# A change to a kernel

A Trainium2 kernel in raw Bass. Each change is traced through the code before it is run; then its result is given, and at the end why.

## The inputs

From the reference program:

~~~python
D_MODEL = 1024
BATCH = 1
SEQ = 256
DEPTH = 1
N_MEM = 256
DA_HEADS = 4
DA_HEAD_DIM = 64
DA_V_DIM = 2 * DA_HEAD_DIM
DA_WIDTH = DA_HEADS * 2 * DA_HEAD_DIM
ROPE_THETA = 10000.0
Q_BLOCK = 128
SSM_WIDTH = 512
SSM_GROUP = 16
SSM_GROUPS = SSM_WIDTH // SSM_GROUP
SSM_STATE = 64
X_HEADS = 4
X_HEAD_DIM = D_MODEL // X_HEADS
N_EXPERTS = 32
TOP_K = 4
D_FF = D_MODEL
SWIGLU_LIMIT = 7.0
SWIGLU_ALPHA = 1.702
MOE_BLOCK = 256
EPS = 1e-6
IN_WIDTH = 3 * DA_WIDTH + SSM_WIDTH + 2 * D_MODEL
IN_SPLITS = (DA_WIDTH, 2 * DA_WIDTH, 3 * DA_WIDTH, 3 * DA_WIDTH + SSM_WIDTH, 3 * DA_WIDTH + SSM_WIDTH + D_MODEL)
kernel_name = 'hybrid_diffattn_s5_moe_encoder_layer'
~~~

The reference program's inputs, by name, type and shape:

~~~text
x: float32 [1, 256, 1024]
mem: float32 [1, 256, 1024]
norm_mix_g: float32 [1, 1024]
w_in: float32 [1, 1024, 4096]
lambda_q1: float32 [1, 64]
lambda_k1: float32 [1, 64]
lambda_q2: float32 [1, 64]
lambda_k2: float32 [1, 64]
subln_g: float32 [1, 128]
ssm_a_re: float32 [1, 2, 32, 64]
ssm_a_im: float32 [1, 2, 32, 64]
ssm_log_dt: float32 [1, 2, 32]
ssm_b_re: float32 [1, 2, 32, 64, 16]
ssm_b_im: float32 [1, 2, 32, 64, 16]
ssm_c_re: float32 [1, 2, 32, 16, 64]
ssm_c_im: float32 [1, 2, 32, 16, 64]
ssm_d: float32 [1, 512]
w_glu: float32 [1, 512, 1024]
w_branch_attn: float32 [1, 512, 1024]
w_branch_ssm: float32 [1, 512, 1024]
w_mix_out: float32 [1, 1024, 1024]
norm_cross_g: float32 [1, 1024]
norm_mem_g: float32 [1, 1024]
w_xq: float32 [1, 1024, 1024]
w_xkv: float32 [1, 1024, 2048]
w_xo: float32 [1, 1024, 1024]
norm_ffn_g: float32 [1, 1024]
w_router: float32 [1, 1024, 32]
b_router: float32 [1, 32]
w_e1: float32 [1, 32, 1024, 2048]
b_e1: float32 [1, 32, 2048]
w_e2: float32 [1, 32, 1024, 1024]
b_e2: float32 [1, 32, 1024]
norm_final_g: float32 [1024]
~~~

## The kernel

This version passes the check below. Parts that the changes do not touch are left out, as marked.

~~~python
from contextlib import ExitStack
import concourse.bass as bass
from concourse import mybir
F32 = mybir.dt.float32
I32 = mybir.dt.int32
ALU = mybir.AluOpType
ACT = mybir.ActivationFunctionType
AX = mybir.AxisListType
P = 128
D = 1024
L = 256
KD = D // P
NT = L // P
HEADS = 4
DH = 64
WA = 512
G, NS, HG = 32, 64, 16
TC = 8
NC = L // TC
NE, TOPK = 32, 4
SLOTS = 64
EXTRA = (L * TOPK - 1) // SLOTS
MAXB = (L + SLOTS - 1) // SLOTS
EPS = 1e-6
LAMBDA_INIT = 0.2
TWO_PI = 6.283185307179586
PI_A, PI_B, PI_C = 6.28125, 0.0019350051879882812, 3.0199159819567e-07
ROUND = 12582912.0
# ... lines 29 to 34 stand in the diff
C_BLK = C_ONE + P
C_M16 = C_BLK + P
C_IOTA = C_M16 + HG
C_COS = C_IOTA + 64
C_SIN = C_COS + NT * 32
C_TRI = C_SIN + NT * 32
C_END = C_TRI + NE
# ... lines 42 to 58 left out
def build(nc, T, out):
    ctx = ExitStack()
    with ctx:
        def sb(name, cols, parts=P, dt=F32):
            return ctx.enter_context(nc.sbuf_tensor(name, [parts, cols], dt))
        def sem(name):
            return ctx.enter_context(nc.semaphore(name))
        ring = sb("ring", 8 * 2048 + 8 * 1024)
        w1 = ring[:, 0:16384].rearrange("p (k n) -> p k n", k=KD)
# ... lines 68 to 81 left out
        braw = ring[:, 17408:18432].rearrange("p (c g h) -> p c g h", c=2, g=G)
        y4 = ring[:, 11264:12288].rearrange("p (t a h) -> p t a h", t=TC, a=8)
        prep = ring[0:G, 8192:16384]
        stage = sb("stage", STAGE * 2048)
# ... lines 86 to 90 left out
        h3 = hres[:, :].rearrange("p (t n) -> p t n", t=NT)
        hnt = sb("hnt", KD * L)
        hnT = hnt[:, :].rearrange("p (k l) -> p k l", k=KD)
        a1 = sb("a1", 2048)
        a2 = sb("a2", 2048)
        t1, t2, t3 = sb("t1", 2048), sb("t2", 2048), sb("t3", 2048)
# ... lines 97 to 100 left out
        usb = a2[:, 0:1024].rearrange("p (t n) -> p t n", t=NT)
# ... lines 102 to 110 left out
        on = t1[:, 1024:2048].rearrange("p (t h e) -> p t h e", t=NT, h=HEADS)
# ... lines 112 to 115 left out
        big = sb("big", 1024 + 4 * HG)
# ... lines 117 to 119 left out
        uT_ = sb("uT_", 1024)
        uT = uT_[:, :].rearrange("p (a n) -> p a n", a=8)
        ct_ = sb("ct_", 1024)
        ct = ct_[:, :].rearrange("p (c j n) -> p c j n", c=2, j=4)
        wi_ = sb("wi_", 1024)
# ... lines 125 to 131 left out
        st = sb("st", 64)
        lamb = sb("lamb", 4 * DH)
        lam8 = sb("lam8", 2 * 2 * 2 * G)
        sm = sb("sm", 3 * NT * 4 + 8)
        idx = sb("idx", NE + EXTRA + 2, dt=I32)
        pt = [ctx.enter_context(nc.psum_tensor(f"pt{i}", [P, 1024], F32)) for i in range(4)]
# ... lines 138 to 157 stand in the diff
        m_w1u = sem("w1_chunks_consumed"); m_w2u = sem("w2_pairs_consumed"); m_st = sem("scatter_transposed")
        m_gs = sem("scatter_ready"); m_g2 = sem("gate_clamped"); m_sig = sem("gate_sigmoid"); m_act = sem("hidden_ready")
        m_at = sem("hidden_turned"); m_hT = sem("hidden_turned_ready"); m_y = sem("y_ready"); m_v = sem("block_dve_step")
        m_sc = sem("scattered")
        cols = {"u": ("w_in", 3 * WA), "q": ("w_in", 0), "k": ("w_in", WA), "v": ("w_in", 2 * WA)}
        SLABS = [(n, *cols[n], D) for n in "uqkv"]
        for n, w, c0, rows, count in (("ga", "w_in", 4 * WA, D, 2), ("gs", "w_in", 6 * WA, D, 2), ("mk", "w_xkv", 0, D, 2),
                                      ("mv", "w_xkv", D, D, 2), ("ba", "w_branch_attn", 0, WA, 2), ("gl", "w_glu", 0, WA, 2),
                                      ("bs", "w_branch_ssm", 0, WA, 2), ("mx", "w_mix_out", 0, D, 2),
                                      ("xq", "w_xq", 0, D, 2), ("xo", "w_xo", 0, D, 2)):
# ... lines 168 to 170 left out
        SLOT_USES = [(i, w, r, c) for i, (_, w, c, rows) in enumerate(SLABS) for r in range(0, rows, WA)]
        SLAB_END = {n: sum(u[0] <= i for u in SLOT_USES) for n, i in SLAB_NO.items()}
        def slab_done(eng, name):
# ... lines 174 to 182 stand in the diff
            else:
                src = w2_dram[bass.ds(e, 1), :, 2 * kk:2 * kk + 2, :].rearrange("a p k n -> p (a k) n")
            eng.dma_start(w2[:, 2 * kk:2 * kk + 2, :], src).then_inc(s_w2[kk], 16)
# ... lines 186 to 201 stand in the diff
        posn = part(6144, NT * NE).rearrange("p (t e) -> p t e", t=NT)
        gate = part(6208, NT * NE).rearrange("p (t e) -> p t e", t=NT)
        lg = part(6272, NT * NE).rearrange("p (t e) -> p t e", t=NT)
        msk = part(6336, NT * NE).rearrange("p (t e) -> p t e", t=NT)
        offs = part(6400, NE + EXTRA + 1)
        pse = part(6464, 2 * NT).rearrange("p (a t) -> p a t", a=2)
        top8 = part(6472, NT * 8).rearrange("p (t e) -> p t e", t=NT)
        rep = part(6488, NT * NE).rearrange("p (t e) -> p t e", t=NT)
        ovf = part(6552, 2 * EXTRA + 1)
        gT = part(6656, L)
        wr = uT_[:, 0:KD * NE].rearrange("p (k e) -> p k e", k=KD)
        nbx = part(7168, 2)[0:NE]
        blk = part(7176, 2 * EXTRA + 1)[0:NE]
        p2 = a1[:, :].rearrange("p (h t l) -> p h t l", h=HEADS, t=NT)
        p2T = t3[:, :].rearrange("p (h k l) -> p h k l", h=HEADS, k=NT)
        glu_flat = big[:, 0:1024]
        hnT_flat = hnt[:, :]
        gfin = t1[:, 0:D]
# ... lines 220 to 226 stand in the diff
                sp.dma_start(h3[:, t], T["x"][0, P * t:P * (t + 1)]).then_inc(s_x[t], 16)
            sp.dma_start(con[:, :], T["consts"]).then_inc(s_con, 16)
            for i, n in enumerate(("norm_mix_g", "norm_mem_g", "norm_cross_g", "norm_ffn_g")):
                sp.dma_start(graw[i * KD:(i + 1) * KD], T[n].rearrange("a (k p) -> (a k) p", p=P)).then_inc(s_gain, 16)
            for i, (slab, w, r, c) in enumerate(SLOT_USES):
                if i >= STAGE:
                    sp.wait_ge(s_used, i - STAGE + 1)
                src = T[w][0, r:r + WA, c:c + WA].rearrange("(k p) n -> p k n", p=P)
                sp.dma_start(slot[i % STAGE], src).then_inc(s_slot[i % STAGE], 16)
                if i + 1 == SLAB_END["xq1"]:
                    sp.wait_ge(S["ytp"], 1)
                    for k in range(KD):
# ... lines 239 to 259 stand in the diff
            sp.wait_ge(s_out, 16 * NT)
        @block.gpsimd
        def _(pool):
            steps = [0]
            def link(ins):
                steps[0] += 1
                ins.then_inc(s_p, 1)
                pool.wait_ge(s_p, steps[0])
# ... lines 268 to 270 left out
            pool.dma_start(are, T["ssm_a_re"].rearrange("a d g p -> g (a d) p")).then_inc(s_small, 16)
            pool.dma_start(aim, T["ssm_a_im"].rearrange("a d g p -> g (a d) p")).then_inc(s_small, 16)
            pool.dma_start(ldt, T["ssm_log_dt"].rearrange("a d g -> g (a d)"),
                           allow_slow_non_contiguous=True).then_inc(s_small, 16)
            pool.wait_ge(S["graw"], 1)
            for c, n in enumerate(("ssm_c_re", "ssm_c_im")):
# ... lines 277 to 291 stand in the diff
            cn = ct[:, 1].rearrange("p j (a h) -> p (j a) h", h=HG)
            for t in range(TC):
                lr = wpow[:, 0, t, :].unsqueeze(2).to_broadcast([P, G, HG])
# ... lines 295 to 305 left out
            pool.dma_start(mn, T["mem"].rearrange("a (t p) n -> p (a t) n", p=P)).then_inc(s_mem, 16)
# ... lines 307 to 314 left out
            pool.dma_start(gffn, T["norm_ffn_g"].broadcast_to([P, D])).then_inc(s_gf, 16)
            pool.dma_start(wr, T["w_router"].rearrange("a (k p) e -> p (a k) e", p=P)).then_inc(s_rt, 16)
            pool.wait_ge(S["xop"], 2)
# ... lines 318 to 325 stand in the diff
            for t in range(NT):
                pool.tensor_tensor(xn[:, t], xn[:, t], gffn, ALU.mult).then_inc(S["hn3"], 1)
        @block.tensor
        def _(pe):
# ... lines 330 to 348 left out
            def natural(slab, u, xT, *who):
                ws = weights(slab)
                take(u, *who)
                for t in range(NT):
                    for k in range(4 * len(ws)):
                        last = pe.matmul(pt[u][:, 512 * t:512 * t + 512], xT[:, k, t * P:(t + 1) * P],
                                         ws[k // 4][:, k % 4, :], start=(k == 0), stop=(k == 4 * len(ws) - 1))
                        if t == NT - 1 and k % 4 == 3:
                            last.then_inc(s_used, 1)
# ... lines 358 to 380 left out
            def natural_tile(ws, t, u, xT, done, halfway=None, between=None):
                take(u, (done, t + 1))
                for n in range(2):
                    if n == 1 and between:
                        between()
                    for k in range(KD):
# ... lines 387 to 392 left out
                        if t == NT - 1 and k % 4 == 3:
                            last.then_inc(s_used, 1)
                        elif k == KD - 1 and n == 1:
                            last.then_inc(S["tile0"], 1)
            def flipped_tile(ws, t, u, m0, xT):
                for m in range(4):
                    for k in range(KD):
# ... lines 400 to 404 left out
                        if t == NT - 1 and m == 3 and k % 4 == 3:
                            last.then_inc(s_used, 1)
# ... lines 407 to 413 left out
            natural("u", PA, hnT, ("usb", 1))
            natural("q", PB, hnT, ("rope", 1))
            pe.wait_ge(S["tabsrc"], 1)
            take(PC, ("taba", 1))
            for c in range(2):
                for t in range(TC):
                    turn(pt[PC][:, (c * TC + t) * G:(c * TC + t + 1) * G], pw[:, c, t, :])
# ... lines 421 to 432 stand in the diff
            take(PC, ("uta", 1))
            for a in range(8):
                last = turn(pt[PC][:, P * a:P * (a + 1)], u5[:, a])
            last.then_inc(S["utp"], 1)
            flipped("ga0", PA, hnT, ("gates", 1))
            for n, src, u in ((1, qn, PD), (2, kn, PC)):
# ... lines 439 to 444 left out
            def scores(h):
# ... lines 446 to 451 left out
                last.then_inc(S["scp"], 1)
            def turn_probs(h):
                pe.wait_ge(S["pwv"], h + 1)
# ... lines 455 to 458 left out
                last.then_inc(S["wtp"], 1)
            def values(h):
                pe.wait_ge(S["wta"], h + 1)
# ... lines 462 to 590 left out
            for i, u in enumerate((PC, PD)):
# ... lines 592 to 598 left out
                last.then_inc(S["xtp"], 1)
            pe.wait_ge(S["mva"], 2)
            for i, u in enumerate((PA, PB)):
# ... lines 602 to 610 left out
                last.then_inc(S["xop"], 1)
# ... lines 612 to 615 left out
            def route(t):
                pe.wait_ge(S["tokv"], 7 + t)
                take(PB, ("lgv", t + 1))
                for k in range(KD):
# ... lines 620 to 626 stand in the diff
            pe.wait_ge(S["msk"], NT)
            take(PD, ("rkv", 1))
            up = con[:, C_UP:C_UP + P]
            pe.matmul(pt[PD][:, 0:NE], up, msk[:, 0, :], start=True, stop=True)
            pe.matmul(pt[PD][:, NE:2 * NE], ones, msk[:, 0, :], start=True, stop=False)
            pe.matmul(pt[PD][:, NE:2 * NE], up, msk[:, 1, :], start=False, stop=True)
# ... lines 633 to 646 left out
            def turn_block():
                for c in range(4):
                    last = turn(pt[PD][:, P * c:P * (c + 1)], xgn[:, P * c:P * (c + 1)])
                last.then_inc(m_xt, 1)
            def scatter(stop, tiles=range(NT)):
                for t in tiles:
                    for n in range(2):
                        last = pe.matmul(pt[(PA, PB)[t]][:, 512 * n:512 * (n + 1)], gsc[:, n, t], ysb, start=False, stop=stop)
                return last
# ... lines 656 to 662 stand in the diff
                        pe.matmul(acc, ident, h3[:, t, 512 * n:512 * (n + 1)], start=True, stop=False)
                        last = pe.matmul(acc, gT[:, P * t:P * (t + 1)], be2[:, 512 * n:512 * (n + 1)], start=False, stop=False)
                return last
# ... lines 666 to 669 left out
            pe.matmul(pt[PD][0:NE, 513:514], con[0:NE, C_TRI:C_TRI + NE], nbx[:, 0:1], start=True, stop=True).then_inc(S["cup"], 1)
            pe.wait_ge(m_xn, 1)
            turn_block()
# ... lines 673 to 690 stand in the diff
                pe.wait_ge(m_selw, it + 1)
                if not first:
                    pe.wait_ge(m_y, it)
                for n in range(2):
                    for t in range(NT):
                        last = turn(pt[PD][:, 512 + P * (NT * n + t):512 + P * (NT * n + t + 1)],
                                    selw[:, t, SLOTS * (1 - n):SLOTS * (3 - n)])
                last.then_inc(m_st, 1)
                if first:
                    start_output().then_inc(m_sc, 1)
                else:
                    pe.wait_ge(m_gs, it)
                    scatter(False).then_inc(m_sc, 1)
                pe.wait_ge(m_act, it + 1)
                for c in range(4):
                    last = turn(pt[PC][:, P * c:P * (c + 1)], hact[:, P * c:P * (c + 1)])
                last.then_inc(m_at, 1)
                pe.wait_ge(m_xn, it + 2)
                turn_block()
                pe.wait_ge(m_hT, it + 1)
                pe.wait_ge(m_gs, it + 1)
                for k in range(KD):
                    if k % 2 == 0:
                        pe.wait_ge(s_w2[k // 2], 16 * (it + 1))
                    for n in range(2):
                        last = pe.matmul(pt[PD][SLOTS * n:SLOTS * (n + 1), 512:1024], hT[:, k % 4, k // 4],
# ... lines 717 to 731 stand in the diff
                scatter(True, (t,)).then_inc(S["accd"], 1)
        @block.scalar
        def _(act):
            def square(src, scratch, col):
                act.activation(scratch, src, ACT.Square, accum_out=st[:, col:col + 1]).then_inc(S["sumsq"], 1)
            def root(src, dst, n, width, count=None):
                if count is not None:
                    act.wait_ge(S["sumsq"], count)
                act.activation(st[:, dst:dst + n], st[:, src:src + n], ACT.Sqrt, scale=1.0 / width,
                               bias=st[:, 60:61]).then_inc(S["root"], 1)
            def copy(dst, src):
                return act.activation(dst, src, ACT.Copy)
            def unit(u, pat=None, **kw):
                return pt[u][:, :] if pat is None else pt[u][:, :].rearrange(pat, **kw)
            act.wait_ge(S["epsv"], 1)
# ... lines 747 to 752 left out
            act.activation(prep[:, 258:260], prep[:, 256:258], ACT.Exp).then_inc(S["dtl"], 1)
            act.wait_ge(S["lamx"], 1)
            act.activation(st[:, 43:45], st[:, 41:43], ACT.Exp).then_inc(S["laml"], 1)
            act.wait_ge(S["mag"], 1)
            act.activation(prep[:, 640:768], prep[:, 384:512], ACT.Exp)
            act.wait_ge(S["red"], 1)
            act.activation(prep[:, 1024:1152], prep[:, 896:1024], ACT.Sin)
            act.activation(prep[:, 1280:1408], prep[:, 1152:1280], ACT.Sin).then_inc(S["trig"], 1)
            slab_done(act, "u")
            copy(usb, unit(PA, "p (t n) -> p t n", t=NT)).then_inc(S["usb"], 1)
            act.wait_ge(S["usb"], 1)
            for t in range(NT):
                for j in range(4):
                    act.dma_start(u4[32 * j + 16 * t:32 * j + 16 * t + 16], usb[:, t, P * j:P * (j + 1)]).then_inc(s_u4, 16)
# ... lines 767 to 773 stand in the diff
            copy(u5, u4.rearrange("p t (a h) -> p a t h", a=8)).then_inc(S["u4r"], 1)
            slab_done(act, "v")
            copy(vn, unit(PB, "p (t n) -> p t n", t=NT)).then_inc(S["vev"], 1)
            act.wait_ge(S["utp"], 1)
            copy(uT_[:, :], unit(PC)).then_inc(S["uta"], 1)
            slab_done(act, "ga0")
            act.wait_ge(S["tabp"], 1)
            copy(a1[:, 0:1024], unit(PA)).then_inc(S["gates"], 1)
            act.wait_ge(S["qkp"], 1)
            copy(t2[:, 1024:2048], unit(PD)).then_inc(S["qka"], 1)
# ... lines 784 to 786 left out
            copy(big[DH:P, 0:1024], pt[PC][DH:P, :]).then_inc(S["qka"], 1)
            def exps(h):
                act.wait_ge(S["smx"], h + 1)
                if h:
                    act.wait_ge(S["wtp"], h)
                for c in range(2):
                    for t in range(NT):
                        i = 2 * c + t
                        act.activation(prob[:, c, t], pt[PD][:, 512 * c + L * t:512 * c + L * (t + 1)], ACT.Exp,
                                       bias=sm[:, i:i + 1], scale=DH ** -0.5, accum_out=sm[:, 8 + i:9 + i]).then_inc(S["pex"], 1)
            def copy_probs(h):
                act.wait_ge(S["wtp"], h + 1)
                if h >= 2:
                    act.wait_ge(S["pvp"], h - 1)
                copy(wT[:, h % 2], pt[PC][:, 0:512].rearrange("p (k l) -> p k l", k=NT)).then_inc(S["wta"], 1)
            exps(0)
            slab_done(act, "ga1")
            copy(a1[:, 1024:2048], unit(PB)).then_inc(S["gates"], 1)
# ... lines 805 to 807 left out
            copy(a2[:, 0:1024], unit(PB)).then_inc(S["gates"], 1)
# ... lines 809 to 834 left out
            for i, u in enumerate((PB, PD)):
                act.wait_ge(S["ztp"], i + 1)
                for c in range(2):
                    src = pt[u][0:NS, :].rearrange("p (a c j k) -> p c k j a", a=4, c=2, j=4)[:, c]
                    dst = zst[0:NS, :, c, :].rearrange("p k (j a) -> p k j a", j=4)[:, :, :, 4 * i:4 * i + 4]
# ... lines 840 to 850 left out
            for c in range(2):
                copy(enter[0:NS, c, :, 1:NC], xst[0:NS, 0:NC - 1, c, :].rearrange("p k g -> p g k")).then_inc(S["enta"], 1)
            slab_done(act, "mv0")
            copy(mvn[:, :, 0:512], unit(PB, "p (t n) -> p t n", t=NT)).then_inc(S["mva"], 1)
# ... lines 855 to 857 left out
            copy(mvn[:, :, 512:1024], unit(PC, "p (t n) -> p t n", t=NT)).then_inc(S["mva"], 1)
# ... lines 859 to 869 left out
            for i, u in enumerate((PC, PD)):
                slab_done(act, f"xq{i}")
                copy(a2[:, 1024 * i:1024 * (i + 1)], unit(u)).then_inc(S["xqa"], 1)
# ... lines 873 to 880 left out
            for i, u in enumerate((PC, PD)):
                act.wait_ge(S["xtp"], i + 1)
                copy(t3[:, 1024 * i:1024 * (i + 1)], unit(u)).then_inc(S["xta"], 1)
            for i, u in enumerate((PA, PB)):
                act.wait_ge(S["xop"], i + 1)
                copy(hnt[:, 1024 * i:1024 * (i + 1)], unit(u)).then_inc(S["xoa"], 1)
# ... lines 887 to 893 stand in the diff
                act.activation(gate[:, t, :], lg[:, t, :], ACT.Exp, bias=pse[:, 0, t:t + 1]).then_inc(S["lex"], 1)
            act.wait_ge(S["gdp"], 1)
            copy(gT[0:NE], pt[PA][0:NE, 0:L]).then_inc(S["gda"], 1)
            def block_of(it):
                act.wait_ge(m_g2, it + 1)
# ... lines 899 to 907 stand in the diff
                block_of(e)
            act.wait_ge(S["ovi"], 1)
            n_extra = act.value_load(idx[0:1, NE + EXTRA + 1:NE + EXTRA + 2], min_val=0, max_val=EXTRA)
            with act.If(n_extra > 0):
                with act.Fori(0, EXTRA) as j:
                    with act.If(n_extra > j):
                        block_of(NE + j)
# ... lines 915 to 921 stand in the diff
            steps = [0]
            def link(ins):
                steps[0] += 1
                ins.then_inc(s_v, 1)
                dve.wait_ge(s_v, steps[0])
            def bc(x, shape):
                return x.to_broadcast(shape)
            def normed(norm, src, dst):
                col = 4 * norm
                dve.wait_ge(S["root"], (1, 2)[norm])
                link(dve.reciprocal(st[:, col + 2:col + 2 + NT], st[:, col + 2:col + 2 + NT]))
                for t in range(NT):
                    dve.tensor_scalar(dst[:, t], src[:, t], st[:, col + 2 + t:col + 3 + t], None, ALU.mult).then_inc(S["normed"], 1)
# ... lines 935 to 939 left out
            def residual_tile(t, u, done):
                if t == 0:
                    dve.wait_ge(S["tile0"], {"mh": 1, "xh": 2}[done])
                else:
                    slab_done(dve, {"mh": "mx1", "xh": "xo1"}[done])
                dve.tensor_tensor(h3[:, t], h3[:, t], pt[u][:, :], ALU.add).then_inc(S[done], 1)
                dve.wait_ge(S[done], t + 1)
            def norm_tile(norm, t):
                col = 4 * norm + 2 + t
                dve.wait_ge(S["root"], 3 + 2 * (norm - 2) + t + 1)
                link(dve.reciprocal(st[:, col:col + 1], st[:, col:col + 1]))
                dve.tensor_scalar(xn[:, t], h3[:, t], st[:, col:col + 1], None, ALU.mult).then_inc(S["normed"], 1)
# ... lines 952 to 956 left out
            dve.memset(st[:, 60:61], EPS).then_inc(S["epsv"], 1)
            normed(0, h3, xn)
            dve.wait_ge(S["graw"], 1)
# ... lines 960 to 966 stand in the diff
                                                st[:, 41 + i:42 + i])
            last.then_inc(S["lamx"], 1)
            are, aim, dt = prep[:, 0:128], prep[:, 128:256], prep[:, 258:260]
            ad, th, mag, kk, red, sn, ab, cs = (prep[:, 384 + 128 * i:512 + 128 * i] for i in range(8))
            d2 = lambda x: x.rearrange("p (d m) -> p d m", d=2)
            dve.wait_ge(s_small, 48)
            dve.wait_ge(S["dtl"], 1)
            dtb = dt.unsqueeze(2).to_broadcast([G, 2, NS])
            dve.tensor_tensor(d2(ad), d2(are), dtb, ALU.mult).then_inc(S["mag"], 1)
# ... lines 976 to 983 left out
            dve.tensor_scalar(ab, ab, TWO_PI / 4, None, ALU.add).then_inc(S["red"], 1)
            dve.wait_ge(S["trig"], 1)
# ... lines 986 to 1017 left out
            last.then_inc(S["tabsrc"], 1)
# ... lines 1019 to 1038 left out
            dve.memset(big[0:DH, 0:1024], 0.0)
            dve.memset(t3[DH:P, 0:1024], 0.0).then_inc(S["kz"], 1)
            dve.wait_ge(S["taba"], 1)
            for c in range(2):
                dve.tensor_copy(ipow[0:NS, c, 0:7], wpow[0:NS, c, 6::-1])
# ... lines 1044 to 1050 stand in the diff
            link(dve.tensor_tensor(bbar[:, 0], tmp_v, bbar[:, 0], ALU.subtract))
            link(dve.tensor_tensor(tmp_v, braw[:, 1], cfr, ALU.mult))
            link(dve.tensor_tensor(bbar[:, 1], braw[:, 0], cfi, ALU.mult))
            link(dve.tensor_tensor(bbar[:, 1], tmp_v, bbar[:, 1], ALU.add))
            link(dve.memset(ring[:, 20480:22528], 0.0))
            for c in range(2):
                dve.tensor_copy(bsplit[0:NS, c, :, 1], bbar[0:NS, c])
                last = dve.tensor_copy(bsplit[NS:P, c, :, 0], bbar[NS:P, c])
            last.then_inc(S["bspl"], 1)
            l8 = lam8[:, 0:128].rearrange("p (f c g) -> p f c g", f=2, c=2)
            for lo, hi, t in ((0, NS, TC - 1), (NS, P, 0)):
                dve.tensor_copy(l8[lo:hi, 0, 0], wpow[lo:hi, 0, t])
                dve.tensor_copy(l8[lo:hi, 1, 1], wpow[lo:hi, 0, t])
# ... lines 1064 to 1070 stand in the diff
            def row_max(h):
                dve.wait_ge(S["scp"], h + 1)
                link(dve.tensor_reduce(sm[:, 4:8], pt[PD][:, :].rearrange("p (i l) -> p i l", i=4), AX.X, ALU.max))
                dve.tensor_scalar(sm[:, 0:4], sm[:, 4:8], -DH ** -0.5, None, ALU.mult).then_inc(S["smx"], 1)
            def weigh(h):
                dve.wait_ge(S["pex"], 4 * (h + 1))
# ... lines 1077 to 1083 left out
                last.then_inc(S["pwv"], 1)
# ... lines 1085 to 1125 left out
            dve.tensor_copy(t1[:, 1024:2048], pt[PA][:, :]).then_inc(S["on"], 1)
# ... lines 1127 to 1131 left out
            for i, u in enumerate((PB, PD)):
                dve.wait_ge(S["ztp"], i + 1)
                for c in range(2):
                    src = pt[u][NS:P, :].rearrange("p (a c j k) -> p c k j a", a=4, c=2, j=4)[:, c]
                    dst = zst[NS:P, :, c, :].rearrange("p k (j a) -> p k j a", j=4)[:, :, :, 4 * i:4 * i + 4]
# ... lines 1137 to 1139 left out
            dve.tensor_reduce(st[:, 20:28], t1[:, 0:1024].rearrange("p (i e) -> p i e", i=8), AX.X, ALU.add).then_inc(S["ssq"], 1)
# ... lines 1141 to 1169 left out
            dve.tensor_tensor(uT_[:, :], glu_flat, pt[PC][:, :], ALU.mult).then_inc(S["osv"], 1)
# ... lines 1171 to 1185 left out
            for i, u in enumerate((PA, PB)):
                dve.wait_ge(S["xsp"], i + 1)
                link(dve.tensor_reduce(sm[:, 24:28], pt[u][:, :].rearrange("p (i l) -> p i l", i=4), AX.X, ALU.max))
                dve.tensor_scalar(sm[:, 4 * i:4 * i + 4], sm[:, 24:28], -(D // HEADS) ** -0.5, None, ALU.mult).then_inc(S["xmx"], 1)
# ... lines 1190 to 1196 left out
                last.then_inc(S["xpn"], 1)
            residual_tile(0, PC, "xh")
            norm_tile(3, 0)
            gained_tile(3, 0, PA)
            residual_tile(1, PD, "xh")
            norm_tile(3, 1)
            dve.memset(part(5200, NT * 3 * SLOTS), 0.0)
            dve.memset(gT, 0.0)
            dve.memset(idx[:, NE:], 0)
            dve.tensor_copy(idx[:, 0:NE], con[:, C_IOTA:C_IOTA + NE])
            link(dve.memset(offs, 0.0))
            def top(t):
                dve.wait_ge(S["lgp"], t + 1)
                dve.tensor_tensor(lg[:, t], pt[PB][:, 512 * t:512 * t + NE], brt, ALU.add).then_inc(S["lgv"], 1)
                dve.wait_ge(S["lgv"], t + 1)
                link(dve.max(top8[:, t], lg[:, t]))
                link(dve.tensor_scalar(pse[:, 0, t:t + 1], top8[:, t, 0:1], -1.0, None, ALU.mult))
                link(dve.memset(top8[:, t, TOPK:8], 3.0e38))
                link(dve.match_replace(rep[:, t], top8[:, t], lg[:, t], -3.0e38))
                dve.tensor_tensor(msk[:, t], lg[:, t], rep[:, t], ALU.not_equal).then_inc(S["msk"], 1)
                dve.wait_ge(S["msk"], t + 1)
# ... lines 1218 to 1220 left out
            for t in range(NT):
# ... lines 1222 to 1225 left out
                dve.tensor_scalar(gate[:, t], gate[:, t], pse[:, 1, t:t + 1], None, ALU.mult).then_inc(S["gdv"], 1)
# ... lines 1227 to 1231 left out
            def place(it, e, chain):
# ... lines 1233 to 1237 left out
                dve.tensor_copy(ecol, con[:, bass.ds(e, 1)].to_broadcast([P, SLOTS])).then_inc(m_sel, 1)
# ... lines 1239 to 1248 left out
            dve.tensor_copy(xgn, pt[PD][:, 0:512]).then_inc(m_xn, 1)
            dve.wait_ge(S["cup"], 1)
            link(dve.tensor_copy(nbx[:, 1:2], pt[PD][0:NE, 513:514]))
            link(dve.tensor_scalar(blk[:, 0:EXTRA], con[0:NE, C_IOTA:C_IOTA + EXTRA], nbx[:, 1:2], None, ALU.is_ge))
# ... lines 1253 to 1259 stand in the diff
            link(dve.tensor_scalar(offs[:, NE:NE + EXTRA], offs[:, NE:NE + EXTRA], 1.0, float(SLOTS), ALU.add, ALU.mult))
            link(dve.tensor_scalar(ovf[:, 0:EXTRA], tab[:, 0:EXTRA], float(NE - 1), None, ALU.min))
            dve.tensor_copy(idx[:, NE:NE + EXTRA], ovf[:, 0:EXTRA])
            dve.tensor_copy(idx[:, NE + EXTRA + 1:], tab[:, 2 * EXTRA:]).then_inc(S["ovi"], 1)
            dve.wait_ge(S["ovi"], 1)
            STEPS = 3
            def block_of(it):
                n = [0]
                def chain(ins):
                    n[0] += 1
                    ins.then_inc(m_v, 1)
                    dve.wait_ge(m_v, it * STEPS + n[0])
                for t in range(NT):
                    last = dve.tensor_scalar(selw[:, t, SLOTS:2 * SLOTS], io, pse[:, 0, t:t + 1], pse[:, 1, t:t + 1],
                                             ALU.is_equal, ALU.mult)
                last.then_inc(m_selw, 1)
                dve.wait_ge(m_selw, it + 1)
                dve.wait_ge(m_w1u, KD * it + 1)
                place(it + 1, dve.value_load(idx[0:1, bass.ds(it + 1, 1)], min_val=0, max_val=NE - 1), chain)
                dve.wait_ge(m_w1u, KD * (it + 1))
                dve.tensor_scalar(hg, pt[PC][:, 0:512], GATE_MAX, None, ALU.min).then_inc(m_g2, 1)
                chain(dve.tensor_scalar(hl, pt[PC][:, 512:1024], GATE_MAX, -GATE_MAX, ALU.min, ALU.max))
                chain(dve.scalar_tensor_tensor(hgl, hl, 1.0, hg, ALU.add, ALU.mult))
                dve.wait_ge(m_sig, it + 1)
                dve.tensor_tensor(hact, hgl, hsg, ALU.mult).then_inc(m_act, 1)
# ... lines 1285 to 1291 stand in the diff
            n_extra = dve.value_load(idx[0:1, NE + EXTRA + 1:NE + EXTRA + 2], min_val=0, max_val=EXTRA)
            with dve.If(n_extra > 0):
                with dve.Fori(0, EXTRA) as j:
                    with dve.If(n_extra > j):
                        block_of(NE + j)
            dve.wait_ge(s_gf, 32)
            for t in range(NT):
                dve.wait_ge(S["root"], 8 + t)
# ... lines 1300 to 1306 left out
def kernel(**inputs):
# ... lines 1308 to 1312 left out
    arrays, T = {}, {}
    for name in _INS:
        a = _np.ascontiguousarray(inputs[name])
        arrays[f"in_{name}"] = a
        T[name] = nc.dram_tensor(f"in_{name}", a.shape, _mybir.dt.from_np(a.dtype), kind="ExternalInput").ap()
    arrays["consts"] = constants()
    T["consts"] = nc.dram_tensor("consts", (P, C_END), F32, kind="ExternalInput").ap()
# ... lines 1320 to 1323 left out
~~~

## The check

Each version is built for the chip and then run in the instruction-level simulator with its race detector on. The run must end, and the outputs must be finite and agree with the reference within bounds. A version can fail by a data race, a semaphore race, a deadlock, NaN or inf, wrong values, a read of memory that it has not written, or a refusal by the build. The simulator fills memory that was never written with NaN and refuses most reads of bytes that still belong to an earlier tile. The race detector takes semaphore waits and drains, with what follows from them, as order. Queue order serves between TensorE's matmuls and transposes, except in the row-tile case below; on another engine it does not order a compute instruction's write after an earlier compute instruction's read, whatever the distance. It also counts as data races, when nothing orders them, two engines on one PSUM bank and 32-partition quadrant, reads included; two matmuls from different row tiles of one tiling mode into one bank and quadrant; and two Pool instructions in which different Q7 cores both read or both write the same 16 partitions, the cores being counted from each operand's start partition. A wait on an engine's compute instruction covers its earlier compute instructions. Most reads of SBUF or PSUM bytes last written under another tensor's name are refused, padding included.

## Change 1, to the kernel above

~~~diff
--- before.py
+++ after.py
@@ -29,6 +29,7 @@
 GATE_MAX = 7.0
 GATE_ALPHA = 1.702
 STAGE = 4
+AHEAD = 5
 C_ID = 0
 C_UP = C_ID + P
 C_ONE = C_UP + P
@@ -138,20 +139,20 @@
         PA, PB, PC, PD = range(4)
         taps_dram = nc.dram_tensor("taps_dram", [G, HG, 272], F32, kind="Internal").ap()
         s_con = sem("const_loaded"); s_x = [sem(f"x_tile{t}_loaded") for t in range(NT)]; s_gain = sem("gains_loaded"); s_small = sem("s5_small_loaded")
-        s_braw = sem("b_loaded"); s_craw = sem("c_loaded"); s_lamb = sem("lambda_loaded"); s_mem = sem("mem_loaded")
+        s_bc = sem("b_and_c_loaded"); s_par = sem("small_parameters_loaded"); s_mem = sem("mem_loaded")
         s_u4 = sem("u4_regrouped"); s_tapw = sem("taps_written"); s_tap0 = sem("lag0_taps_written"); s_toep = sem("toeplitz_loaded")
-        s_rt = sem("router_loaded"); s_b1 = sem("expert_bias_loaded"); s_gf = sem("final_gain_loaded")
-        s_out = sem("out_written"); s_dskip = sem("d_loaded")
+        s_rt = sem("router_and_biases_loaded"); s_gf = sem("final_gain_loaded")
+        s_out = sem("out_written")
         s_slot = [sem(f"slot{i}_loaded") for i in range(STAGE)]
         s_used = sem("slots_used")
-        s_v = sem("dve_step"); s_a = sem("act_step"); s_p = sem("pool_step")
-        names = """root tile0 epsv ssq u4r usb dtl mag red trig tabsrc tabp taba bspl vev utp uta ctp cta scp smx pex pwv wtp wta pvp on
+        s_v = sem("dve_step"); s_p = sem("pool_step")
+        names = """root tile0 epsv ssq u4r usb dtl mag red trig tabsrc tabp taba bspl vev utp uta cta scp smx pex pwv wtp wta pvp on
             otp ota lamx laml bp s5wd kp kta k0p kse kz ltp lta ltv zp zka zkv ztp zva zvv scan enta entv mka mva
             sgm bav yp ygel ytp graw yta gls osv bsv mh xqa xsp xmx xex xpn xtp xta xop xoa xh lgp lgv lex msk
             rkp rkv gdv gdp gda cup cuv ovp ovi hn3 gfin accd rope gates qkp qka sumsq normed tokp
             tokv""".split()
         S = {n: sem(n) for n in names}
-        s_w1 = [sem(f"w1_chunk{k}_loaded") for k in range(KD)]
+        s_w1 = [[sem(f"w1_chunk{k}_loaded") for k in range(KD)], [sem(f"w1_chunk{k}_loaded_odd") for k in range(AHEAD)]]
         s_w2 = [sem(f"w2_pair{k}_loaded") for k in range(KD // 2)]
         m_sel = sem("block_selected"); m_selw = sem("block_weighted"); m_x = sem("block_gathered")
         m_xn = sem("block_tokens_copied"); m_xt = sem("block_tokens_turned"); m_xT = sem("block_tokens_ready")
@@ -174,9 +175,23 @@
             eng.wait_ge(s_used, SLAB_END[name])
         w1_dram = T["w_e1"].rearrange("a e (k p) n -> (a e) k p n", p=P)
         w2_dram = T["w_e2"].rearrange("a e (k p) n -> (a e) p k n", p=P)
-        def load_w1(eng, e, k):
+        odd = [(a1[:, 0:1024], a1[:, 1024:2048]), (t2[:, 1024:2048], ct_[:, :]), (big[:, 0:1024], t1[:, 1024:2048]),
+               (stage[:, 0:1024], stage[:, 1024:2048]), (stage[:, 2048:3072], stage[:, 3072:4096])]
+        def w1_cols(par, k, c):
+            if par and k < AHEAD:
+                return odd[k][c // D][:, c % D:c % D + 512]
+            return w1[:, k, c:c + 512]
+        def w1_loaded(par, k, it):
+            if k >= AHEAD:
+                return s_w1[0][k], 16 * (it + 1)
+            return (s_w1[1][k], 16 * (it + 1)) if par else (s_w1[0][k], 8 * it + 16)
+        def load_w1(eng, e, k, par=0):
             src = w1_dram[0, k] if e is None else w1_dram[bass.ds(e, 1), k].rearrange("a p n -> p (a n)")
-            eng.dma_start(w1[:, k, :], src).then_inc(s_w1[k], 16)
+            if par and k < AHEAD:
+                for c in range(2):
+                    eng.dma_start(odd[k][c], src[:, D * c:D * (c + 1)]).then_inc(s_w1[1][k], 16)
+            else:
+                eng.dma_start(w1[:, k, :], src).then_inc(s_w1[0][k], 16)
         def load_w2(eng, e, kk):
             if e is None:
                 src = w2_dram[0, :, 2 * kk:2 * kk + 2, :]
@@ -186,16 +201,16 @@
         block = ctx.enter_context(nc.Block())
         def part(a, n):
             return stage[:, a:a + n]
-        xgn = part(0, 512)
-        xT = part(512, 512).rearrange("p (c n s) -> p c n s", c=4, n=2)
-        hg = part(1024, 512)
-        hl = part(1536, 512)
-        hgl = part(2048, 512)
-        hsg = part(2560, 512)
-        hact = part(3072, 512)
-        hT = part(3584, 512).rearrange("p (c g s) -> p c g s", c=4, g=2)
-        ysb = part(4096, 512)
-        gsc = part(4608, 512).rearrange("p (n t l) -> p n t l", n=2, t=NT)
+        xgn = part(4096, 512)
+        xT_flat = part(4608, 512)
+        xT = xT_flat.rearrange("p (c n s) -> p c n s", c=4, n=2)
+        hg, hl, hgl, hsg = (hnt[:, 512 * i:512 * (i + 1)] for i in range(4))
+        hact = wi_[:, 0:512]
+        hT_flat = wi_[:, 512:1024]
+        hT = hT_flat.rearrange("p (c g s) -> p c g s", c=4, g=2)
+        ysb = part(7680, 512)
+        gsc_flat = uT_[:, 512:1024]
+        gsc = gsc_flat.rearrange("p (n t l) -> p n t l", n=2, t=NT)
         ecol = part(5120, SLOTS)
         selw = part(5200, NT * 3 * SLOTS).rearrange("p (t s) -> p t s", t=NT)
         sel = part(5888, NT * SLOTS).rearrange("p (t s) -> p t s", t=NT)
@@ -220,7 +235,7 @@
         be1 = t3
         gffn = wi_[:, :]
         be2 = t2[:, 0:D]
-        brt = t1[:, 1024:1024 + NE]
+        brt = uT_[:, KD * NE:(KD + 1) * NE]
         @block.sync
         def _(sp):
             for t in range(NT):
@@ -239,21 +254,31 @@
                         load_w1(sp, None, k)
                     for k in range(KD // 2):
                         load_w2(sp, None, k)
-            def refill(it, e):
+            def refill(it, e, par, first=False):
                 for k in range(KD):
-                    sp.wait_ge(m_w1u, KD * (it - 1) + k + 1)
-                    load_w1(sp, e, k)
+                    if k >= AHEAD:
+                        sp.wait_ge(m_w1u, KD * (it - 1) + k + 1)
+                    elif not first:
+                        sp.wait_ge(m_w1u, KD * (it - 2) + k + 1)
+                    load_w1(sp, e, k, par)
+                    if first and k == 2:
+                        sp.wait_ge(s_used, len(SLOT_USES) - 2)
                 for kk in range(KD // 2):
                     sp.wait_ge(m_w2u, (KD // 2) * (it - 1) + kk + 1)
                     load_w2(sp, e, kk)
-            with sp.Fori(1, NE) as e:
-                refill(e, e)
+            sp.wait_ge(S["xtp"], 2)
+            sp.wait_ge(S["xop"], 2)
+            refill(1, 1, 1, first=True)
+            with sp.Fori(1, NE // 2) as pair:
+                refill(pair * 2, pair * 2, 0)
+                refill(pair * 2 + 1, pair * 2 + 1, 1)
             sp.wait_ge(S["ovi"], 1)
             n_extra = sp.value_load(idx[0:1, NE + EXTRA + 1:NE + EXTRA + 2], min_val=0, max_val=EXTRA)
             with sp.If(n_extra > 0):
-                with sp.Fori(0, EXTRA) as j:
-                    with sp.If(n_extra > j):
-                        refill(NE + j, sp.value_load(idx[0:1, bass.ds(NE + j, 1)], min_val=0, max_val=NE - 1))
+                with sp.Fori(0, (EXTRA + 1) // 2) as pair:
+                    for par in range(2):
+                        with sp.If(n_extra > pair * 2 + par):
+                            refill(pair * 2 + NE + par, sp.value_load(idx[0:1, bass.ds(pair * 2 + NE + par, 1)], min_val=0, max_val=NE - 1), par)
             for t in range(NT):
                 sp.wait_ge(S["gfin"], t + 1)
                 sp.dma_start(out[0, P * t:P * (t + 1)], h3[:, t]).then_inc(s_out, 16)
@@ -277,15 +302,15 @@
                 for d in range(2):
                     dst = craw[:, c, :, d * NS:(d + 1) * NS]
                     src = T[n][0, d].rearrange("(j a) h p -> (a h) j p", j=4)
-                    pool.dma_start(dst, src).then_inc(s_craw, 16)
+                    pool.dma_start(dst, src).then_inc(s_bc, 16)
             for c, n in enumerate(("ssm_b_re", "ssm_b_im")):
                 for d in range(2):
-                    pool.dma_start(braw[d * NS:(d + 1) * NS, c], T[n][0, d].rearrange("g p h -> p g h")).then_inc(s_braw, 16)
+                    pool.dma_start(braw[d * NS:(d + 1) * NS, c], T[n][0, d].rearrange("g p h -> p g h")).then_inc(s_bc, 16)
             for i, n in enumerate(("lambda_q1", "lambda_k1", "lambda_q2", "lambda_k2")):
-                pool.dma_start(lamb[:, i * DH:(i + 1) * DH], T[n].broadcast_to([P, DH])).then_inc(s_lamb, 16)
-            pool.dma_start(st[:, 32:33], T["subln_g"].rearrange("a p -> p a"), allow_slow_non_contiguous=True).then_inc(s_dskip, 16)
+                pool.dma_start(lamb[:, i * DH:(i + 1) * DH], T[n].broadcast_to([P, DH])).then_inc(s_par, 16)
+            pool.dma_start(st[:, 32:33], T["subln_g"].rearrange("a p -> p a"), allow_slow_non_contiguous=True).then_inc(s_par, 16)
             pool.dma_start(st[:, 36:40], T["ssm_d"].rearrange("a (j p) -> p (a j)", p=P),
-                           allow_slow_non_contiguous=True).then_inc(s_dskip, 16)
+                           allow_slow_non_contiguous=True).then_inc(s_par, 16)
             pool.wait_ge(S["taba"], 1)
             pool.wait_ge(S["cta"], 1)
             cr = ct[:, 0].rearrange("p j (a h) -> p (j a) h", h=HG)
@@ -318,8 +343,8 @@
             pool.dma_start(brt, T["b_router"].broadcast_to([P, NE])).then_inc(s_rt, 16)
             pool.memset(t2[:, 0:D], 0.0)
             link(pool.memset(t3[:, :], 0.0))
-            pool.dma_start(t3[0:NE, :], T["b_e1"].rearrange("a e n -> (a e) n")).then_inc(s_b1, 16)
-            pool.dma_start(t2[0:NE, 0:D], T["b_e2"].rearrange("a e n -> (a e) n")).then_inc(s_b1, 16)
+            pool.dma_start(t3[0:NE, :], T["b_e1"].rearrange("a e n -> (a e) n")).then_inc(s_rt, 16)
+            pool.dma_start(t2[0:NE, 0:D], T["b_e2"].rearrange("a e n -> (a e) n")).then_inc(s_rt, 16)
             pool.dma_start(gfin, T["norm_final_g"].rearrange("(a n) -> a n", a=1).broadcast_to([P, D])).then_inc(s_gf, 16)
             pool.wait_ge(s_gf, 32)
             pool.wait_ge(S["tokp"], 8)
@@ -421,12 +446,12 @@
             for c in range(2):
                 last = turn(pt[PC][:, 512 + c * G:512 + (c + 1) * G], prep[:, 4096 + c * P:4096 + (c + 1) * P])
             last.then_inc(S["tabp"], 1)
-            pe.wait_ge(s_craw, 64)
+            pe.wait_ge(s_bc, 128)
             take(PD, ("cta", 1))
             for c in range(2):
                 for j in range(4):
                     last = turn(pt[PD][:, (4 * c + j) * P:(4 * c + j + 1) * P], craw[:, c, j, :])
-            last.then_inc(S["ctp"], 1)
+            last.then_inc(S["tabp"], 1)
             natural("k", PA, hnT, ("rope", 2))
             natural("v", PB, hnT, ("vev", 1))
             pe.wait_ge(S["u4r"], 1)
@@ -620,7 +645,7 @@
                     last = pe.matmul(pt[PB][:, 512 * t:512 * t + NE], hnT[:, k, P * t:P * (t + 1)], wr[:, k, :],
                                      start=(k == 0), stop=(k == KD - 1))
                 last.then_inc(S["lgp"], 1)
-            pe.wait_ge(s_rt, 32)
+            pe.wait_ge(s_rt, 64)
             route(0)
             turn_tile(xn, 1, PC, 3)
             route(1)
@@ -656,7 +681,7 @@
             def start_output():
                 take(PA)
                 take(PB)
-                pe.wait_ge(s_b1, 32)
+                pe.wait_ge(s_rt, 64)
                 for t in range(NT):
                     for n in range(2):
                         acc = pt[(PA, PB)[t]][:, 512 * n:512 * (n + 1)]
@@ -673,18 +698,18 @@
             pe.wait_ge(S["cuv"], 1)
             pe.matmul(pt[PD][:, 512:512 + 2 * EXTRA + 1], ones[0:NE, :], blk[:, :], start=True, stop=True).then_inc(S["ovp"], 1)
             take(PC)
-            def block_of(it, first=False):
+            def block_of(it, par, first=False):
                 pe.wait_ge(m_xT, it + 1)
                 for b in range(2):
                     for g in range(2):
                         pe.matmul(pt[PC][SLOTS * g:SLOTS * (g + 1), 512 * b:512 * (b + 1)], ecol,
                                   be1[:, D * b + 512 * g:D * b + 512 * (g + 1)], start=True, stop=False)
                 for k in range(KD):
-                    pe.wait_ge(s_w1[k], 16 * (it + 1))
+                    pe.wait_ge(*w1_loaded(par, k, it))
                     for b in range(2):
                         for g in range(2):
                             last = pe.matmul(pt[PC][SLOTS * g:SLOTS * (g + 1), 512 * b:512 * (b + 1)], xT[:, k % 4, k // 4],
-                                             w1[:, k, D * b + 512 * g:D * b + 512 * (g + 1)], start=False, stop=(k == KD - 1))
+                                             w1_cols(par, k, D * b + 512 * g), start=False, stop=(k == KD - 1))
                     last.then_inc(m_w1u, 1)
                 pe.wait_ge(m_sel, it + 2)
                 gather()
@@ -717,15 +742,18 @@
                                          w2[:, k, 512 * n:512 * (n + 1)], start=(k == 0), stop=(k == KD - 1))
                     if k % 2:
                         last.then_inc(m_w2u, 1)
-            block_of(0, first=True)
-            with pe.Fori(1, NE) as e:
-                block_of(e)
+            block_of(0, 0, first=True)
+            block_of(1, 1)
+            with pe.Fori(1, NE // 2) as pair:
+                block_of(pair * 2, 0)
+                block_of(pair * 2 + 1, 1)
             pe.wait_ge(S["ovi"], 1)
             n_extra = pe.value_load(idx[0:1, NE + EXTRA + 1:NE + EXTRA + 2], min_val=0, max_val=EXTRA)
             with pe.If(n_extra > 0):
-                with pe.Fori(0, EXTRA) as j:
-                    with pe.If(n_extra > j):
-                        block_of(NE + j)
+                with pe.Fori(0, (EXTRA + 1) // 2) as pair:
+                    for par in range(2):
+                        with pe.If(n_extra > pair * 2 + par):
+                            block_of(pair * 2 + NE + par, par)
             pe.wait_ge(m_y, NE + n_extra)
             pe.wait_ge(m_gs, NE + n_extra)
             for t in range(NT):
@@ -767,7 +795,7 @@
             act.wait_ge(S["tabp"], 1)
             copy(wi_[:, 0:512], pt[PC][:, 0:512])
             copy(lam8[:, 0:2 * G], pt[PC][:, 512:512 + 2 * G]).then_inc(S["taba"], 1)
-            act.wait_ge(S["ctp"], 1)
+            act.wait_ge(S["tabp"], 2)
             copy(ct_[:, 0:512], pt[PD][:, 0:512])
             act.activation(ct_[:, 512:1024], pt[PD][:, 512:1024], ACT.Copy, scale=-1.0).then_inc(S["cta"], 1)
             act.wait_ge(s_u4, 8 * 16)
@@ -887,7 +915,7 @@
             act.activation(st[:, 61:62], st[:, 60:61], ACT.Sqrt)
             for t in range(NT):
                 act.wait_ge(S["xh"], t + 1)
-                square(h3[:, t], a1[:, 0:D], 12 + t)
+                square(h3[:, t], pt[PC][:, :], 12 + t)
                 root(12 + t, 14 + t, 1, D, 3 * NT + t + 1)
             for t in range(NT):
                 act.wait_ge(S["msk"], t + 1)
@@ -899,9 +927,9 @@
                 act.activation(hsg, hg, ACT.Sigmoid, scale=GATE_ALPHA).then_inc(m_sig, 1)
                 act.wait_ge(m_st, it + 1)
                 act.wait_ge(m_sc, it + 1)
-                copy(part(4608, 512), pt[PD][:, 512:1024]).then_inc(m_gs, 1)
+                copy(gsc_flat, pt[PD][:, 512:1024]).then_inc(m_gs, 1)
                 act.wait_ge(m_at, it + 1)
-                copy(part(3584, 512), pt[PC][:, 0:512]).then_inc(m_hT, 1)
+                copy(hT_flat, pt[PC][:, 0:512]).then_inc(m_hT, 1)
                 act.wait_ge(m_w2u, (KD // 2) * (it + 1))
                 copy(ysb, pt[PD][:, 512:1024]).then_inc(m_y, 1)
             with act.Fori(0, NE) as e:
@@ -915,7 +943,7 @@
             act.activation(st[:, 61:62], st[:, 60:61], ACT.Sqrt)
             for t in range(NT):
                 act.wait_ge(S["accd"], t + 1)
-                square(pt[(PA, PB)[t]][:, :], a1[:, t * D:(t + 1) * D], 16 + t)
+                square(pt[(PA, PB)[t]][:, :], hnt[:, t * D:(t + 1) * D], 16 + t)
                 root(16 + t, 18 + t, 1, D, 4 * NT + t + 1)
         @block.vector
         def _(dve):
@@ -960,7 +988,7 @@
             link(dve.tensor_copy(gains[:, :], pt[PA][:, 0:4 * KD]))
             gained(0, 0, PC, hnT)
             gained(0, 1, PD, hnT)
-            dve.wait_ge(s_lamb, 64)
+            dve.wait_ge(s_par, 96)
             for i in range(2):
                 last = dve.tensor_tensor_reduce(lamb[:, 2 * i * DH:(2 * i + 1) * DH], lamb[:, 2 * i * DH:(2 * i + 1) * DH],
                                                 lamb[:, (2 * i + 1) * DH:(2 * i + 2) * DH], 1.0, 0.0, ALU.mult, ALU.add,
@@ -1044,7 +1072,7 @@
                 dve.tensor_copy(ipow[NS:P, c, 1:8], wpow[NS:P, c, 7:0:-1])
                 dve.memset(ipow[0:NS, c, 7], 1.0 - c)
                 link(dve.memset(ipow[NS:P, c, 0], 1.0 - c))
-            dve.wait_ge(s_braw, 64)
+            dve.wait_ge(s_bc, 128)
             cfr, cfi = (lam8[:, c * G:(c + 1) * G].unsqueeze(2).to_broadcast([P, G, HG]) for c in range(2))
             link(dve.tensor_tensor(tmp_v, braw[:, 0], cfr, ALU.mult))
             link(dve.tensor_tensor(bbar[:, 0], braw[:, 1], cfi, ALU.mult))
@@ -1064,7 +1092,7 @@
                 dve.tensor_copy(l8[lo:hi, 0, 1], wpow[lo:hi, 1, t])
                 link(dve.tensor_scalar(l8[lo:hi, 1, 0], wpow[lo:hi, 1, t], -1.0, None, ALU.mult))
             dve.wait_ge(S["laml"], 1)
-            dve.wait_ge(s_dskip, 32)
+            dve.wait_ge(s_par, 96)
             link(dve.tensor_tensor(st[:, 45:46], st[:, 44:45], st[:, 43:44], ALU.subtract))
             link(dve.tensor_scalar(st[:, 45:46], st[:, 45:46], LAMBDA_INIT, None, ALU.subtract))
             link(dve.tensor_scalar(st[:, 33:34], st[:, 32:33], 1.0 - LAMBDA_INIT, None, ALU.mult))
@@ -1253,7 +1281,7 @@
             link(dve.tensor_scalar(blk[:, EXTRA:2 * EXTRA], blk[:, 0:EXTRA], nbx[:, 0:1], None, ALU.mult))
             dve.tensor_copy(blk[:, 2 * EXTRA:2 * EXTRA + 1], nbx[:, 0:1]).then_inc(S["cuv"], 1)
             dve.wait_ge(m_xt, 1)
-            dve.tensor_copy(part(512, 512), pt[PD][:, 0:512]).then_inc(m_xT, 1)
+            dve.tensor_copy(xT_flat, pt[PD][:, 0:512]).then_inc(m_xT, 1)
             dve.wait_ge(S["ovp"], 1)
             tab = pt[PD][:, 512:512 + 2 * EXTRA + 1]
             link(dve.tensor_tensor(offs[:, NE:NE + EXTRA], con[:, C_IOTA:C_IOTA + EXTRA], tab[:, EXTRA:2 * EXTRA], ALU.subtract))
@@ -1285,7 +1313,7 @@
                 dve.wait_ge(m_x, it + 2)
                 dve.tensor_copy(xgn, pt[PD][:, 0:512]).then_inc(m_xn, 1)
                 dve.wait_ge(m_xt, it + 2)
-                dve.tensor_copy(part(512, 512), pt[PD][:, 0:512]).then_inc(m_xT, 1)
+                dve.tensor_copy(xT_flat, pt[PD][:, 0:512]).then_inc(m_xT, 1)
                 assert n[0] == STEPS
             with dve.Fori(0, NE) as e:
                 block_of(e)
~~~

### Trace

1. The hunks, in order.
- Constant: `AHEAD = 5`.
- Semaphores: b and c merge into `s_bc`; lambda and d into `s_par`; router and expert biases into `s_rt`; `ctp` folds into `tabp`; `s_a` goes; `s_w1` becomes 8 plus 5.
- W1 helpers: `odd` places chunks 0..4 of odd blocks in `a1`, `t2` upper, `ct_`, `big`, `t1` upper and `stage[:, 0:4096]`. `load_w1` issues two DMAs for these.
- Views: `xgn`, `xT`, `ysb` move inside `stage`; `hg/hl/hgl/hsg` go to `hnt`, `hact/hT` to `wi_`, `gsc` and `brt` to `uT_`.
- SP: new `refill` waits, a first refill before the loop, pair loops.
- Pool, PE, ACT, DVE: waits renamed, parity loops, the norm scratch moves to `pt[PC]`, the final scratch to `hnt`.

2. Merged semaphores. `s_bc` gets 4 craw and 4 braw DMAs, 8*16 = 128, and both waits ask 128. `s_par` gets 4 + 1 + 1 DMAs = 96, and both waits ask 96. `s_rt` gets `wr`, `brt`, `b_e1`, `b_e2` = 64, and both PE waits ask 64. Every wait takes the full total, so no partial completion can satisfy one. Both craw and braw DMAs are issued by Pool with no wait printed between them, so 128 is reachable.

3. `tabp`. PE increments it after the table turns, then after the c turns. ACT waits 1 for the tables and 2 before `ct_`. PE matmuls complete in program order, so value 1 means the first. Closed.

4. Semaphore count: removed are braw, craw, lamb, b1, dskip, s_a, ctp (7); added are s_bc, s_par and five odd ones (7). Net zero.

5. W1 counts. Even block 0, k<5: 8*0+16 = 16, one DMA. Block 2: 32, two DMAs. Block 30: 256 = 16*16. Block 32 (extra): 272 = 17 DMAs. Odd block 1: wait 32, two DMAs of 16. Block 3: 64. Block 31: 512 = 32 DMAs. For k>=5: 16*(it+1), one DMA a block. All agree.

6. Refill reuse. `refill(2)` for k=0 waits `m_w1u` >= 8*0+1 = 1, block 0 having consumed chunk 0. `refill(3)` k=4 waits 8*1+5 = 13, block 1 having consumed its chunk 4. k=5 of block 2 waits 8*1+6 = 14. PE in block 1 needs chunks loaded by `refill(1)`, which SP issues first; its k=5 waits 6, from block 0. No cycle.

7. Extra loop. (15+1)//2 = 8 pairs, indices 32..47; `idx` has 32+15+2 = 49 columns. The last odd index is guarded by `n_extra > 15`, never true. PE and SP use the same condition, so they agree; ACT and DVE run j = 0..14. Closed.

8. Norm scratch in `pt[PC]`. Is PC still being read by another engine? `square(h3[:, 0], pt[PC]...)` follows `xh` >= 1, incremented by the DVE add that read PC. Tile 1's residual is in PD. The next printed PE use of PC, `turn_tile(xn, 1, PC, 3)`, needs `xn` tile 1, which DVE writes after `root` of tile 1, and that follows both squares. `root` waits `sumsq` before ACT writes the scratch again. An fp32 ScalarE write to PSUM is legal, as the Trainium skill's PSUM page says.

9. New stage views. `xgn` 4096..4607, `xT` 4608..5119, `ecol` from 5120: disjoint. `ysb` 7680..8191 lies above `blk`, which ends at 7206. `uT_`: `wr` 0..255, `brt` 256..287, `gsc` 512..1023: disjoint. `hg` and the rest in `hnt` are first written after block 0's matmuls, later on PE than the router's reads of `hnT`. The final `square` into `hnt` follows `accd`, after the last `m_gs`.

10. First odd load, chunks 0..2. SP waits `xtp` >= 2 and `xop` >= 2. `a1` held `p2`, which the `xtp` turns read; `t1` upper no longer holds `brt`. Some readers of `big`, `ct_` and `t2` upper are in left-out lines and are not guessed at.

11. First odd load, chunks 3 and 4. These write `stage[:, 0:2048]` and `stage[:, 2048:4096]`, the first two 2048-column pieces of the weight staging area. Which uses sit there last? `SLOT_USES` counts: u,q,k,v 4*2 = 8; ga, gs, mk, mv 4 each = 16, total 24; ba, gl, bs 2 each = 6, total 30; mx, xq, xo 4 each = 12, total 42. Use i goes to `slot[i % 4]`: 38 in slot 2, 39 in slot 3, 40 in slot 0, 41 in slot 1. Uses 38, 39 are xo0; 40, 41 are xo1.

12. Is the guard enough? After k=2: `sp.wait_ge(s_used, len(SLOT_USES) - 2)`, i.e. 40. Uses 0..39 are then released. `natural_tile` releases at `t == NT - 1 and k % 4 == 3`: n=0 gives 39 and 40, n=1 gives 41 and 42. At 40, PE has finished the n=0 half of tile 1 and is about to run n=1, eight matmuls reading xo1. Those stand in slots 0 and 1. The slot definition is left out, but `stage` is sized `STAGE * 2048`, and the in-order layout is the natural one.

13. Could another wait cover it? For `first` with k<5 the `m_w1u` wait is skipped. `xop` is the attention-value product, ahead of the xo projection. SP's own issue of uses 40 and 41 gives no reader order. Nothing printed orders the chunk 3 DMA into `stage[:, 0:1024]` after the PE reads of xo1 in tile 1's second half. The DMA is free to write as soon as the count reaches 40.

14. Remaining: `ysb` and `xgn` lie in slots 2 and 3 and are written by DVE and ACT after `residual_tile(1, PD, "xh")`, which waits for xo1 in full. Those are ordered.

15. Weighing. Counts, parity and moved views close. The wait of 40 where slots 0 and 1 are released at 41 and 42 leaves a DMA write unordered against TensorE reads of the same bytes, on every schedule. Wrong values could follow, but the race detector should meet the overlap first. The forecast is a data race on `stage[:, 0:4096]` between the first odd refill and the xo projection; the remaining doubt is the hidden slot layout.

Verdict before the run: it fails with a data race (chance of passing: 8 in 100).

### Result

The version failed with a data race.

~~~text
RaceCondition: Single-core race (core 0)
WRITE(stage) without proper synchronization with prior op READ(stage) which is PE instruction #1068, but this WRITE is only synchronized with PE instructions through #1059. The current op is SDMA packets on HWDGE queue of SP (qSPDynamicHW) engines 0,1,2,3,4,5,6,7,8,9,10,11,12,13,14,15 (#67 on engine 0).
Prior Instruction I-2112 :  PE Matmult out=[dt.float32@pt3_set+512:[[1024, 128], [1, 512]]] in=[dt.float32@stage_set:[[8192, 128], [1, 512]], dt.float32@hnt_set+128:[[2048, 128], [1, 128]]] start_tensor_calc=True stop_tensor_calc=False tile_size=(128, 128) tile_position=(0, 0) 
Current Instruction I-161 :  SP DMACopy wait:S[slots_used]>=40 out=[dt.float32@stage_set:[[8192, 128], [1, 1024]]] in=[dt.float32@in_w_e1_set+2883584:[[2048, 128], [1, 1024]]] queue=qSPDynamicHW mode=Copy oob_is_err=True cce_op=AluOpType.bypass single_packet=False ant_dge_precooked=True  update:S[w1_chunk3_loaded_odd]+=16
~~~

## Trying a fix

Steps 11 to 13 found this. DMA I-161, behind `S[slots_used]>=40`, writes chunk 3 into `stage` over the bytes that PE instruction #1068 reads, while its order reaches only #1059. The repair must wait for all 42 uses, which covers chunks 3 and 4.

~~~diff
--- before.py
+++ after.py
@@ -263,5 +263,5 @@
                     load_w1(sp, e, k, par)
                     if first and k == 2:
-                        sp.wait_ge(s_used, len(SLOT_USES) - 2)
+                        sp.wait_ge(s_used, len(SLOT_USES))
                 for kk in range(KD // 2):
                     sp.wait_ge(m_w2u, (KD // 2) * (it - 1) + kk + 1)
~~~

A count of 42 comes from the last xo1 matmul, so both stage chunks follow every weight read. SP has issued all slot loads before this wait, and xo1 needs nothing from the odd refill, so no cycle arises. The semaphore totals stay. Chunks 0 to 2 were issued earlier without a report, yet left-out later users of their buffers, or a race inside the block loop, may still show. Chance of passing: 86 in 100.

The patched version passed the check.

The run confirms that 42 clears the race, with no second fault shown; it was not run on a chip. The patch cures the fault. "The repair must wait for all 42 uses" is too strong for chunk 3: it overlays use 40 alone, which 41 releases, and chunk 4 needs 42. Given up is chunk 3's overlap with `xo1`'s second half. A narrower form, not run, is a wait of 41 before chunk 3 and one of 42 before chunk 4.

## Why change 1 failed

The deciding rule is in the code: a count of 40 does not cover the last reads of uses 40 and 41, those of tile 1's second half. On a chip the DMA could overwrite weights not yet read, since by the Trainium skill engines and DMA are ordered only through semaphores; wrong numbers are possible (not run on a chip). In the original, all of block 1's W1 chunks went to `w1` in `ring`, so no W1 refill touched `stage`.

The trace in hindsight. Steps 11 to 13 decided it, and they hold. Step 12 rested on a left-out slot layout ("the natural one"); the message confirms that the read at the start of `stage` is one of tile 1's second half. Step 10 left the readers of `big`, `ct_` and `t2` upper open; the patched version keeps those three targets and passes, which settles them for the simulator only.

To carry over. When a prefetch reuses staging slots before the last slab is consumed, map the waited release count through the slot rotation to the columns it really frees, and compare them with the columns the DMA writes.
